# A change to a kernel

A Trainium2 kernel in Tile. Each change is traced through the code before it is run; then its result is given, and at the end why.

## The inputs

From the reference program:

~~~python
D_MODEL = 1024
BATCH = 1
SEQ = 256
DEPTH = 2
RET_HEADS = 4
RET_DK = 128
RET_DV = 128
RET_CHUNK = 128
ROPE_BASE = 10000.0
NSA_HEADS = 8
NSA_KV_GROUPS = 2
NSA_HPG = NSA_HEADS // NSA_KV_GROUPS
NSA_HD = 64
CMP_BLOCK = 32
CMP_STRIDE = 16
SLC_BLOCK = 64
N_SELECT = 8
FORCED_LOCAL = 2
FORCE_BONUS = 1.0e4
WINDOW = 512
Q_BLOCK = 128
HGRN_HEADS = 8
HGRN_DK = D_MODEL // HGRN_HEADS
HGRN_DV = D_MODEL // HGRN_HEADS
HGRN_CHUNK = 64
D_FF = -(-8 * D_MODEL // (3 * 256)) * 256
EPS = 1e-6
EVEN_SIZES = ([RET_HEADS * RET_DK] * 2 + [RET_HEADS * RET_DV] * 2 + [NSA_HEADS * NSA_HD]
              + [NSA_KV_GROUPS * NSA_HD] * 6 + [3 * NSA_HEADS])
EVEN_IN = sum(EVEN_SIZES)
EVEN_MIX = RET_HEADS * RET_DV + NSA_HEADS * NSA_HD
ODD_SIZES = [HGRN_HEADS * HGRN_DK] * 2 + [HGRN_HEADS * HGRN_DV] * 2
ODD_IN = sum(ODD_SIZES)
ODD_MIX = HGRN_HEADS * HGRN_DV
N_EVEN = (DEPTH + 1) // 2
N_ODD = DEPTH // 2
CHUNK = 64
N_A_LAYERS = DEPTH // 2
N_B_LAYERS = DEPTH - N_A_LAYERS
def setup_inputs(seed=0):
    out = dict(first_inputs(seed))
    for name, value in second_inputs(seed + 1).items():
        if name != "x":
            out[name + "_2"] = value
    return out
def setup_inputs(seed=0):
    import zlib
    import numpy as np
    out = dict(_drawn_inputs(seed))
    spreads = {}
    factors = {'cmp_pos_k': 8.0, 'a_subln_g_2': 8.0, 'b_rel_bias_2': 5.777}
    for name, (base, spread) in spreads.items():
        noise = np.random.default_rng([zlib.crc32(name.encode()), seed]).standard_normal(out[name].shape)
        drawn = base * np.exp(spread * noise) if base else spread * noise
        out[name] = __import__('jax').numpy.asarray(drawn.astype(out[name].dtype))
    for name, factor in factors.items():
        out[name] = (out[name] * factor).astype(out[name].dtype)
    return out
~~~

## The kernel

This version passes the check below. Parts that the changes do not touch are left out, as marked.

~~~python
import math
from contextlib import ExitStack
import numpy as np
import concourse.bass as bass
import concourse.tile as tile
from concourse import mybir
F32 = mybir.dt.float32
F32R = mybir.dt.float32r
AF = mybir.ActivationFunctionType
ALU = mybir.AluOpType
AX = mybir.AxisListType
PSUM = bass.MemoryType.PSUM
S = 256
D = 1024
FF = 2816
NFF = FF // 128
BIG = 1.0e30
HUGE = 3.0e38
ALPHA = 4.0 ** 0.25
NDEFER = 8
LAMBDA_INIT = 0.8 - 0.6 * math.exp(-0.3 * 0)
LEVELS = (1, 2, 4, 8, 16)
NLEV = len(LEVELS)
V_MIX, V_FFN, V_FIN, V_LNG, V_LNB, V_HG, V_SUB, V_LB, NVEC = 0, 16, 32, 40, 72, 104, 105, 106, 114
def _constants():
# ... lines 26 to 28 left out
    def rope(half, rep):
        inv = (f32(10000.0) ** (-np.arange(half, dtype=f32) / f32(half))).astype(f32)
        ang = (np.arange(S, dtype=f32)[:, None] * inv[None, :]).astype(f32)
        c, s = np.cos(ang).astype(f32).T, np.sin(ang).astype(f32).T
        return np.tile(c, (rep, 1)), np.tile(s, (rep, 1))
# ... lines 34 to 55 left out
    out["levmask"] = np.tile(lev.reshape(32, -1), (4, 1))
# ... lines 57 to 61 left out
_CONST = _constants()
_TABLES = ("cos_r", "sin_r", "cos_d", "sin_d", "dmat")
_COFF = {}
# ... lines 65 to 69 left out
NCONST = _n
def _fm(w):
    k, f = w.shape
    return np.ascontiguousarray(w.reshape(k // 128, 128, f // 128, 128).transpose(2, 1, 0, 3)).reshape(f // 128, 128, k)
def _out(w, early):
    f = _fm(w)
    n = 8 - early
    late = f[:, :, early * 128:].reshape(n, 8 // n, 128, n * 128).transpose(0, 2, 1, 3).reshape(n, 128, 1024)
    return f[:, :, :early * 128], late
def _tm(w, per):
    k, f = w.shape
    g = k // 128 // per
    return np.ascontiguousarray(w.reshape(g, per, 128, f).transpose(0, 2, 1, 3)).reshape(g, 128, per * f)
def _cols(v):
    return np.ascontiguousarray(v.reshape(-1, 128).T)
def layout(inp):
# ... lines 86 to 115 left out
    w1 = lambda n: a[n][0].reshape(2, 16, 64, 64).transpose(0, 2, 1, 3).reshape(128, 1024)
    pos = lambda n: np.tile(a[n][0].T, (2, 1))
# ... lines 118 to 143 left out
    wk = a["kv_w_2"]
# ... lines 145 to 151 left out
def model(tc, I, out, stop=99):
    with ExitStack() as es:
        _model(es, tc, I, out, stop)
def _model(es, tc, I, out, stop):
    nc = tc.nc
    V, A, T, G = nc.vector, nc.scalar, nc.tensor, nc.gpsimd
    def pool(name, bufs, **kw):
        return es.enter_context(tc.tile_pool(name=name, bufs=bufs, **kw))
    cst = pool("cst", 1)
    wr, wh, wl = pool("wr", 5), pool("wh", 6), pool("wl", 6)
    xp, hp, sp = pool("xp", 6), pool("hp", 6), pool("sp", 2)
    bp, wk = pool("bp", 13), pool("wk", 2)
    pa, pt = pool("pa", 3, space=PSUM), pool("pt", 5, space=PSUM)
    class State:
        def __init__(self):
            self.t = [None] * 4
        def pair(self, i):
            if self.t[i] is None:
                self.t[i] = xp.tile([128, 2, S], F32, tag="x", name="x")
            return self.t[i]
        def at(self, d, n):
            t = self.pair(d // 2)
            return t if n == 2 else t[:, d % 2:d % 2 + 1]
        def __getitem__(self, d):
            return self.t[d // 2][:, d % 2]
    vec = cst.tile([128, NVEC], F32, name="vec")
    nc.scalar.dma_start(out=vec, in_=I["vec"])
    X = State()
    nc.sync.dma_start(out=X.pair(0), in_=I["x"][:, 0:2])
    ident = cst.tile([128, 128], F32, name="ident")
    cs = cst.tile([128, NCONST - 128], F32, name="cs")
    def C(name):
        o, n = _COFF[name]
        return cs[:, o - 128:o - 128 + n]
    ones = cst.tile([128, 128], F32, name="ones")
    V.memset(ones, 1.0)
    mhalf = cst.tile([128, 16], F32, name="mhalf")
    V.memset(mhalf, -0.5)
    mcol = cst.tile([128, 1], F32, name="mcol")
    V.memset(mcol, 1.0 / D)
    ncol = cst.tile([128, 1], F32, name="ncol")
    V.memset(ncol, -1.0 / D)
    def weights(ap, n):
        raw = wr.tile([128, n], F32, tag="w", name="raw")
        nc.sync.dma_start(out=raw, in_=ap)
        hi = wh.tile([128, n], F32R, tag="w", name="hi")
        A.activation(hi, raw, AF.Copy)
        lo = wl.tile([128, n], F32R, tag="w", name="lo")
        V.tensor_tensor(out=lo, in0=raw, in1=hi.bitcast(F32), op=ALU.subtract)
        return hi, lo
    def mm3(ps, hi, lo, k, h, first, last):
        a, b = hi[:, k * 128:k * 128 + 128], lo[:, k * 128:k * 128 + 128]
        T.matmul(ps, a, h[0], start=first, stop=False, skip_group_check=True)
        T.matmul(ps, a, h[1], start=False, stop=False, skip_group_check=True)
        T.matmul(ps, b, h[0], start=False, stop=last, skip_group_check=True)
    PB = {"s0": 1, "s1": 1, "tr": 2, "po": 1}
    turn = [0]
    def bank():
        return pa.tile([128, 2, S], F32, tag="pa", name="pa")
    def att(tag, shape=(128, 512)):
        if tag == "sc":
            turn[0] ^= 1
            tag = f"s{turn[0]}"
        return pt.tile(list(shape), F32, tag=tag, name=tag, bufs=PB[tag])
    def big(name="b", dt=F32):
        return bp.tile([128, 2, S], dt, tag="big", name=name)
    def proj_fm(w, tiles, H, first=None):
        ps = bank()
        for j, f in enumerate(tiles):
            hi, lo = first[j] if first else weights(w[f], 1024)
            for k in range(8):
                mm3(ps[:, j], hi, lo, k, H[k], k == 0, k == 7)
        return ps
    def proj_tm(w, n, per, H):
        ps = [pa.tile([128, n], F32, tag="pa", name="pv") for t in range(2)]
        for g in range(8 // per):
            hi, lo = weights(w[g], per * n)
            for i in range(per):
                k = g * per + i
                a, b = hi[:, i * n:(i + 1) * n], lo[:, i * n:(i + 1) * n]
                for t in range(2):
                    xh, xl = H[k][0][:, t * 128:t * 128 + 128], H[k][1][:, t * 128:t * 128 + 128]
                    T.matmul(ps[t], xh, a, start=k == 0, stop=False)
                    T.matmul(ps[t], xh, b, start=False, stop=False)
                    T.matmul(ps[t], xl, a, start=False, stop=k == 7)
        return ps
    def hpair():
        return [hp.tile([128, 2, S + 2], F32R, tag=t, name=t) for t in ("hh", "hl")]
    def split(src, out, scale=None):
        h, l = out
        if scale is None:
            A.activation(h, src, AF.Copy)
            V.tensor_tensor(out=l, in0=src, in1=h.bitcast(F32), op=ALU.subtract)
        else:
            A.activation(h, src, AF.Copy, scale=scale)
            V.scalar_tensor_tensor(out=l, in0=src, scalar=scale, in1=h.bitcast(F32),
                                   op0=ALU.mult, op1=ALU.subtract)
    def split_pair(src, scale=None):
        h = hpair()
        split(src, [x[:, :, 0:S] for x in h], scale)
        return [(h[0][:, i, 0:S], h[1][:, i, 0:S]) for i in range(2)]
    class Acc:
        def __init__(self):
            self.t, self.src = None, []
        def add(self, src, d, n):
            if d < 4:
                self.src.append(src)
                if d == 2:
                    self.t = sp.tile([128, 2, S], F32, tag="acc", name="acc")
                    V.tensor_tensor(out=self.t, in0=self.src[0], in1=src, op=ALU.add)
                    self.src = []
            elif d == 4:
                V.tensor_tensor(out=self.t, in0=self.t, in1=src, op=ALU.add)
            else:
                self.src += [src[:, i] for i in range(n)]
        def total(self, ps, col=mcol):
            parts = [self.t[:, i] for i in range(2)] + self.src
            for i, p in enumerate(parts):
                for t in range(2):
                    T.matmul(ps[:, t:t + 1], p[:, t * 128:t * 128 + 128], col, start=i + t == 0,
                             stop=i == len(parts) - 1, skip_group_check=True)
    def square(src, n):
        sq = sp.tile([128, 2, S], F32, tag="sq", name="sq", bufs=4)[:, 0:n]
        A.activation(sq, src, AF.Square)
        return sq
    def rpow(v, n, eps):
        r = sp.tile([128, n], F32, tag="rp", name="rp", bufs=6)
        G.tensor_scalar(out=r, in0=v, scalar1=eps, scalar2=None, op0=ALU.add)
        G.tensor_tensor(out=r, in0=r, in1=mhalf[:, :n], op=ALU.pow)
        return r
    def spread(cols, ps):
        for i, c in enumerate(cols):
            for t in range(2):
                T.matmul(ps[:, i, t * 128:t * 128 + 128], c[:, t:t + 1].to_broadcast([128, 128]), ident,
                         start=True, stop=True)
    def rms_stats(acc, eps=1e-6):
        ps = att("po", (128, 2))
        acc.total(ps)
        v = sp.tile([128, 2], F32, tag="v2", name="v2", bufs=6)
        V.tensor_copy(v, ps)
        rt = rpow(v, 2, eps)
        pb = att("po", (128, 1, S))
        spread([rt], pb)
        rb = sp.tile([128, S], F32, tag="rb", name="rb", bufs=2)
        V.tensor_copy(rb, pb[:, 0])
        return rb, rt
    def prep(X, goff):
        acc, H = Acc(), []
        for d in range(8):
            if d % 2 == 0:
                hl = hpair()
            o = [x[:, d % 2, 0:S] for x in hl]
            split(X[d], o, vec[:, goff + d:goff + d + 1])
            H.append(o)
        for d in range(0, 8, 2):
            acc.add(square(X.pair(d // 2), 2), d, 2)
        rb, rt = rms_stats(acc)
        return H, rb, rt
    def two(ap, n=2):
        return ap.unsqueeze(1).to_broadcast([128, n, S])
    OUT = ((0, 2), (2, 2), (4, 2), (6, 1), (7, 1))
    def ffn(H, w1, w3, w2, rb):
        gs, acc = [], []
        def down(f0, f1, last):
            for o, (d0, n) in enumerate(OUT):
                if len(acc) <= o:
                    acc.append(att(("sc", "sc", "tr", "tr", "po")[o], (128, n, S)))
                for j in range(n):
                    hi, lo = weights(w2[d0 + j][:, f0 * 128:f1 * 128], (f1 - f0) * 128)
                    for k in range(f0, f1):
                        mm3(acc[o][:, j], hi, lo, k - f0, gs[k], k + j == 0, last and k == f1 - 1)
                if last:
                    yield d0, n, acc[o]
        def gate(p1, p3, n, bias=None, up=None):
            s = wk.tile([128, 2, S], F32, tag="ev", name="fs", bufs=4)[:, 0:n]
# ... lines 327 to 330 left out
            else:
                a = wk.tile([128, 2, S], F32, tag="ev", name="fa", bufs=4)
# ... lines 333 to 335 left out
            gg = wk.tile([128, 2, S], F32, tag="ev", name="fg", bufs=4)[:, 0:n]
# ... lines 337 to 341 left out
        def up(f0, f1, H):
            for f in range(f0, f1, 2):
                p1, p3 = bank(), bank()
                for j in range(2):
                    for ps, w in ((p1, w1), (p3, w3)):
                        hi, lo = weights(w[f + j], 1024)
                        for k in range(8):
                            mm3(ps[:, j], hi, lo, k, H[k], k == 0, k == 7)
                gg = gate(p1, p3, 2)
                g = [big("gh", F32R), big("gl", F32R)]
                split(gg, g)
                gs.extend((g[0][:, j], g[1][:, j]) for j in range(2))
        def deferred(f0, f1):
            for f in range(f0, f1):
                a, ab = H.project(w1, f)
                b, bb = H.project(w3, f)
                gg = gate(a.unsqueeze(1), b.unsqueeze(1), 1, ab, bb)
                if f % 2 == 0:
                    g = [big("gh", F32R), big("gl", F32R)]
                o = [x[:, f % 2] for x in g]
                split(gg[:, 0], o)
                gs.append(o)
# ... lines 364 to 371 left out
    def out_proj(w, M):
# ... lines 373 to 375 left out
        for i, (d0, n) in enumerate(OUT):
            ps = pa.tile([128, n, S], F32, tag="pa", name="pa") if i < 3 else att("sc", (128, n, S))
# ... lines 378 to 391 left out
    def residual(X, gen):
        Y = State()
        for d, n, ps in gen:
            V.tensor_tensor(out=Y.at(d, n), in0=ps, in1=X.at(d, n), op=ALU.add)
        return Y
    class Norm:
        def __init__(self, src, gen, idx, defer=True):
# ... lines 399 to 401 left out
            for d, n, ps in gen:
                z = wk.tile([128, 2, S], F32, tag="t2", name="z", bufs=3)[:, 0:n]
# ... lines 404 to 420 left out
            st = sp.tile([128, 4], F32, tag="st4", name="st4")
            V.tensor_copy(st, ps)
            m2 = sp.tile([128, 2], F32, tag="m2", name="m2")
            V.tensor_tensor(out=m2, in0=st[:, 0:2], in1=st[:, 0:2], op=ALU.mult)
            v0 = sp.tile([128, 2], F32, tag="v0", name="v0")
            V.tensor_tensor(out=v0, in0=st[:, 2:4], in1=m2, op=ALU.subtract)
            v = sp.tile([128, 2], F32, tag="v2", name="v2", bufs=6)
            V.tensor_scalar(out=v, in0=v0, scalar1=0.0, scalar2=None, op0=ALU.max)
            r = rpow(v, 2, 1e-5)
            mr = sp.tile([128, 2], F32, tag="mr", name="mr")
# ... lines 431 to 433 left out
            self.rm = wk.tile([128, 2, S], F32, tag="t2", name="rm", bufs=3)
            A.activation(self.rm, pb, AF.Copy)
        def normalize(self, need=True):
            self.Y, self.H = self.zg, []
            for i in range(4):
                y = self.zg.pair(i)
                c = wk.tile([128, 2, S], F32, tag="ev", name="c", bufs=4)
# ... lines 441 to 449 left out
        def project(self, w, f):
            ps = pa.tile([128, S + 2], F32, tag="pa", name="pd")
            hi, lo = weights(w[f], 1024)
            for k in range(8):
                mm3(ps, hi, lo, k, self.HD[k], k == 0, k == 7)
            c = sp.tile([128, 2], F32, tag="dc", name="dc", bufs=4)
            V.tensor_copy(c, ps[:, S:S + 2])
            t = wk.tile([128, S], F32, tag="y", name="y", bufs=3)
            V.tensor_tensor(out=t, in0=ps[:, 0:S], in1=self.rm[:, 0], op=ALU.mult)
            V.scalar_tensor_tensor(out=t, in0=self.rm[:, 1], scalar=c[:, 0:1], in1=t, op0=ALU.mult, op1=ALU.add)
            return t, c[:, 1:2]
    def finish(X):
        for i in range(4):
            nc.sync.dma_start(out=out[:, 2 * i:2 * i + 2], in_=X.pair(i))
    def transpose_to(ps, src):
        T.transpose(ps, src, ident)
    recent = [None]
    def rope_pair(ps, cc, ss, name):
        c2 = wk.tile([128, 2, S], F32, tag="ev", name="c2", bufs=4)
        s2 = wk.tile([128, 2, S], F32, tag="ev", name="s2", bufs=4)
        V.tensor_tensor(out=c2, in0=ps, in1=two(cc), op=ALU.mult)
        V.tensor_tensor(out=s2, in0=ps, in1=two(ss), op=ALU.mult)
        o = big(name)
        V.tensor_tensor(out=o[:, 0], in0=c2[:, 0], in1=s2[:, 1], op=ALU.subtract)
        recent[0] = V.tensor_tensor(out=o[:, 1], in0=s2[:, 0], in1=c2[:, 1], op=ALU.add)
        return o
    def load_table(i):
        t = big("tab")
        nc.sync.dma_start(out=t, in_=I["tables"][:, i * 512:(i + 1) * 512].rearrange("p (a b) -> p a b", a=2))
        return t
    def tables(tab, rb):
        t = big("rope")
        V.tensor_tensor(out=t, in0=tab, in1=two(rb), op=ALU.mult)
        return t[:, 0], t[:, 1]
    def head_norm(ps, k, eps, nh=4):
        ss = sp.tile([128, nh], F32, tag="hs", name="hs", bufs=6)
        for h in range(nh):
            j = wk.tile([128, 128], F32, tag="junk", name="junk")
            A.activation(j, ps[:, h * 128:h * 128 + 128], AF.Square, scale=math.sqrt(k / 128.0), accum_out=ss[:, h:h + 1])
        r = rpow(ss, nh, eps * k)
        on = wk.tile([128, nh, 128], F32, tag="t2", name="on", bufs=3)
        V.tensor_tensor(out=on, in0=ps.rearrange("p (h e) -> p h e", h=nh),
                        in1=r.unsqueeze(2).to_broadcast([128, nh, 128]), op=ALU.mult)
        return on
    def pv(po, h, at, v):
        hf, hh = divmod(h, 4)
        c = slice(hh * 128, hh * 128 + 128)
        i = h % 2
        o0, o1 = po[:, i * 128:i * 128 + 128], po[:, 256 + i * 128:384 + i * 128]
        T.matmul(o0, at[:, 0:128], v[2 * hf][:, c], start=True, stop=True)
        T.matmul(o1, at[:, 128:256], v[2 * hf][:, c], start=True, stop=False)
        T.matmul(o1, at[:, 256:384], v[2 * hf + 1][:, c], start=False, stop=True)
    hat = [cst.tile([128, 2, 384], F32, name=f"hat{i}") for i in range(3)]
    lmask = cst.tile([128, NLEV, 32], mybir.dt.uint8, name="lmask")
    lb = cst.tile([128, 8], F32, name="lb")
    om = cst.tile([128, 8], F32, name="om")
    lt = cst.tile([128, 256], F32, name="lt")
    vg = cst.tile([128, NVEC], F32, name="vg")
    gbs = [cst.tile([128, 3, 8, 2], F32R, name=f"gb{i}") for i in range(2)]
    lm0 = C("levmask")[:, NLEV * 32:]
    def late_constants():
        V.tensor_copy(lmask, C("levmask")[:, 0:NLEV * 32].rearrange("p (l c) -> p l c", l=NLEV))
        for a in hat:
            G.memset(a, 0.0)
        le = cst.tile([128, 8], F32, name="le")
        lg = vg[:, V_LB:V_LB + 8]
        V.tensor_tensor(out=le, in0=lg, in1=lg, op=ALU.subtract)
        A.activation(le, le, AF.Exp)
        V.reciprocal(lb, le)
        V.tensor_tensor(out=lb, in0=lb, in1=le, op=ALU.mult)
        V.tensor_tensor(out=lb, in0=lb, in1=lb, op=ALU.subtract)
        V.tensor_scalar(out=lb, in0=lb, scalar1=0.0, scalar2=None, op0=ALU.max)
        V.tensor_scalar(out=om, in0=lb, scalar1=-1.0, scalar2=1.0, op0=ALU.mult, op1=ALU.add)
        for i in range(3):
            for j, o in enumerate((V_LNG, V_LNB)):
                c = vg[:, o + 8 * i:o + 8 * i + 8]
                A.activation(gbs[0][:, i, :, j], c, AF.Copy)
                V.tensor_tensor(out=gbs[1][:, i, :, j], in0=c, in1=gbs[0].bitcast(F32)[:, i, :, j], op=ALU.subtract)
    def even_mixer(X):
        we = I["w_e"]
        first = [weights(we[4], 1024)]
        for i in range(1, 4):
            nc.sync.dma_start(out=X.pair(i), in_=I["x"][:, 2 * i:2 * i + 2])
        first.append(weights(we[5], 1024))
        nc.scalar.dma_start(out=ident, in_=I["const"][:, 0:128])
        H, rb, rt = prep(X, V_MIX)
        w1 = [big("w1").rearrange("p a b -> p (a b)") for i in range(4)]
        cw = cst.tile([128, 128], F32, name="cw")
        def late_loads(after):
            for t in [cs, cw, lt, vg] + w1:
                G.tensor_copy(t[:, 0:1], after)
            nc.scalar.dma_start(out=cw, in_=I["cmpw"][:, 2048:2176])
            for i in range(4):
                nc.scalar.dma_start(out=w1[i], in_=I["cmpw"][:, i * 512:(i + 1) * 512])
                w1[i] = w1[i].rearrange("p (l j) -> p l j", l=8)
            nc.scalar.dma_start(out=cs, in_=I["const"][:, 128:])
            nc.scalar.dma_start(out=vg, in_=I["vec"])
            nc.scalar.dma_start(out=lt, in_=I["lam"])
        pos = cw[:, 0:64].rearrange("p (v a l) -> p v a l", v=2, a=2)
        w2 = cw[:, 64:128]
        ps = proj_fm(we, (4, 5), H, first)
        kvc = big("kvc")
        V.tensor_tensor(out=kvc, in0=ps, in1=two(rb), op=ALU.mult)
        late_loads(kvc[:, 0, 0:1])
        ps = proj_tm(I["w_ev"], 280, 2, H)
        vsw, gates = [], cst.tile([128, 2, 24], F32, name="gates")
        for t in range(2):
            v = big("vsw").rearrange("p a b -> p (a b)")
            A.activation(v[:, 0:280], ps[t], AF.Copy, scale=rt[:, t:t + 1])
            th = sp.tile([128, 24], F32, tag="gt", name="gt")
            A.activation(th, v[:, 256:280], AF.Tanh, scale=0.5)
            V.tensor_scalar(out=gates[:, t], in0=th, scalar1=0.5, scalar2=0.5, op0=ALU.mult, op1=ALU.add)
            vsw.append(v)
        gv = gates.rearrange("p t (b g j) -> p t b g j", b=3, g=2)
        fl = [big("fl").rearrange("p g (n l) -> p g n l", l=16) for v in range(2)]
        for v in range(2):
            V.memset(fl[v][64:128, :, 15, :], 0.0)
        kv4 = kvc.rearrange("p v (n l) -> p v n l", l=16)
        for v in range(2):
            for a in range(2):
                n = 16 - a
                for g in range(2):
                    r = slice(64 * g, 64 * g + 64)
                    V.tensor_tensor(out=fl[v][64 * a:64 * a + 64, g, 0:n], in0=kv4[r, v, a:16],
                                    in1=pos[r, v, a].unsqueeze(1).to_broadcast([64, n, 16]), op=ALU.add)
# ... lines 575 to 578 left out
        sm = lambda nm, n=32: sp.tile([128, n], F32, tag=nm, name=nm, bufs=1)
        u, u2, u3, u4, u5 = (sm(f"gu{i}") for i in range(5))
        V.tensor_copy(u, ph)
        V.tensor_tensor(out=u2, in0=u, in1=u, op=ALU.mult)
        V.tensor_scalar(out=u3, in0=u2, scalar1=0.044715, scalar2=1.0, op0=ALU.mult, op1=ALU.add)
        V.tensor_tensor(out=u4, in0=u3, in1=u, op=ALU.mult)
        A.activation(u5, u4, AF.Tanh, scale=math.sqrt(2.0 / math.pi))
        ge = sm("ge")
        V.scalar_tensor_tensor(out=ge, in0=u5, scalar=1.0, in1=u, op0=ALU.add, op1=ALU.mult)
        pk = att("po", (128, 16))
        for g in range(2):
            T.matmul(pk[64 * g:64 * g + 64], w2[0:64], ge[0:64, 16 * g:16 * g + 16], start=True, stop=True)
        kcm = sm("kcm", 16)
        V.tensor_scalar(out=kcm, in0=pk, scalar1=0.5, scalar2=None, op0=ALU.mult)
        gx = cst.tile([128, 4, 32], F32, name="gx")
        V.tensor_scalar(out=gx[64:128], in0=ge[64:128].unsqueeze(1).to_broadcast([64, 4, 32]),
                        scalar1=0.5, scalar2=None, op0=ALU.mult)
        pv = att("po", (128, 64))
        T.matmul(pv, gx[64:128].rearrange("p a b -> p (a b)"), w2[64:128], start=True, stop=True)
        vbd = big("vbd").rearrange("p a (b c) -> p (a b) c", c=64)
        V.tensor_tensor(out=vbd, in0=pv.unsqueeze(1).to_broadcast([128, 8, 64]),
                        in1=C("blk8").unsqueeze(2).to_broadcast([128, 8, 64]), op=ALU.mult)
        rbq = sp.tile([128, S], F32, tag="rbq", name="rbq", bufs=1)
        V.tensor_scalar(out=rbq, in0=rb, scalar1=-0.125, scalar2=None, op0=ALU.mult)
        nq = []
        for p in range(2):
            ps = proj_fm(we, (6 + 2 * p, 7 + 2 * p), H)
            q = big("nq")
            V.tensor_tensor(out=q, in0=ps, in1=two(rbq), op=ALU.mult)
            nq += [q[:, 0], q[:, 1]]
        ps = proj_fm(we, (10, 11), H)
        ksw = big("ksw")
        V.tensor_tensor(out=ksw, in0=ps, in1=two(rb), op=ALU.mult)
        late_constants()
        pcs = [att("sc", (128, 2, 4, 16)) for g in range(2)]
        for g in range(2):
            r = slice(64 * g, 64 * g + 64)
            for t in range(2):
                for j in range(4):
                    T.matmul(pcs[g][:, t, j], nq[j][r, t * 128:t * 128 + 128], kcm[r], start=True, stop=True)
        sc = wk.tile([128, 2, 4, 2, 16], F32, tag="csc", name="csc", bufs=1)
        cm = C("cmpmask").rearrange("p (t n) -> p t n", t=2)
        for g in range(2):
            V.tensor_tensor(out=sc[:, :, :, g], in0=pcs[g], in1=cm.unsqueeze(2).to_broadcast([128, 2, 4, 16]),
                            op=ALU.add)
        mn = sp.tile([128, 16], F32, tag="cmn", name="cmn", bufs=1)
        scv = sc.rearrange("p t j g n -> p (t j g) n")
        V.tensor_reduce(out=mn, in_=scv, axis=AX.X, op=ALU.min)
        V.tensor_scalar(out=mn, in0=mn, scalar1=1e20, scalar2=None, op0=ALU.min)
        V.tensor_tensor(out=scv, in0=scv, in1=mn.unsqueeze(2).to_broadcast([128, 16, 16]), op=ALU.subtract)
        A.activation(scv, scv, AF.Exp, scale=-1.0)
        sm_ = sp.tile([128, 16], F32, tag="csm", name="csm", bufs=1)
        V.tensor_reduce(out=sm_, in_=scv, axis=AX.X, op=ALU.add)
        V.tensor_scalar(out=sm_, in0=sm_, scalar1=1e-30, scalar2=None, op0=ALU.max)
        rc = sp.tile([128, 2, 4, 2], F32, tag="crc", name="crc", bufs=1)
        V.reciprocal(rc.rearrange("p t j g -> p (t j g)"), sm_)
        for t in range(2):
            V.tensor_tensor(out=rc[:, t], in0=rc[:, t], in1=gv[:, t, 0].rearrange("p g j -> p j g"), op=ALU.mult)
        V.tensor_tensor(out=scv, in0=scv, in1=rc.rearrange("p t j g -> p (t j g)").unsqueeze(2).to_broadcast([128, 16, 16]),
                        op=ALU.mult)
        pct = att("tr", (128, S))
        for t in range(2):
            transpose_to(pct[:, t * 128:t * 128 + 128], sc[:, t].rearrange("p j g n -> p (j g n)"))
        pc = wk.tile([128, S], F32, tag="pc", name="pc", bufs=1)
        A.activation(pc, pct, AF.Copy)
        mask = C("causal")
        M = []
        def nsa_head(j, g):
            r = slice(64 * g, 64 * g + 64)
            e = [wk.tile([128, 384], F32, tag="e", name="e", bufs=5) for b in range(2)]
            m = sp.tile([128, 2, 2], F32, tag="nm", name="nm", bufs=6)
            for b in range(2):
                pp = att("sc", (128, 384))
                T.matmul(pp[:, 0:256], nq[j][r, 128:256], ksw[r, b], start=True, stop=True)
                T.matmul(pp[:, 256:384], nq[j][r, 0:128], ksw[r, b, 0:128], start=True, stop=True)
                V.tensor_tensor_reduce(out=e[b][:, 0:256], in0=pp[:, 0:256], in1=mask, scale=1.0, scalar=HUGE,
                                       op0=ALU.add, op1=ALU.min, accum_out=m[:, 1, b:b + 1])
                V.tensor_tensor_reduce(out=e[b][:, 256:384], in0=pp[:, 256:384], in1=mask[:, 128:256], scale=1.0, scalar=HUGE,
                                       op0=ALU.add, op1=ALU.min, accum_out=m[:, 0, b:b + 1])
            s = sp.tile([128, 2, 2], F32, tag="ns", name="ns", bufs=6)
            for b in range(2):
                A.activation(e[b][:, 0:256], e[b][:, 0:256], AF.Exp, scale=-1.0, bias=m[:, 1, b:b + 1],
                             accum_out=s[:, 1, b:b + 1])
                A.activation(e[b][:, 256:384], e[b][:, 256:384], AF.Exp, scale=-1.0, bias=m[:, 0, b:b + 1],
                             accum_out=s[:, 0, b:b + 1])
            rc = sp.tile([128, 2, 2], F32, tag="nr", name="nr", bufs=6)
            V.reciprocal(rc.rearrange("p a b -> p (a b)"), s.rearrange("p a b -> p (a b)"))
            V.tensor_tensor(out=rc, in0=rc, in1=gv[:, :, 1:3, g, j], op=ALU.mult)
            pT = []
            for b in range(2):
                V.tensor_scalar(out=e[b][:, 0:256], in0=e[b][:, 0:256], scalar1=rc[:, 1, b:b + 1], scalar2=None, op0=ALU.mult)
                V.tensor_scalar(out=e[b][:, 256:384], in0=e[b][:, 256:384], scalar1=rc[:, 0, b:b + 1], scalar2=None, op0=ALU.mult)
                pp = att("tr", (128, 384))
                transpose_to(pp[:, 0:128], e[b][:, 256:384])
                transpose_to(pp[:, 128:256], e[b][:, 0:128])
                transpose_to(pp[:, 256:384], e[b][:, 128:256])
                t = wk.tile([128, 384], F32, tag="pT", name="pT", bufs=5)
                A.activation(t, pp, AF.Copy)
                pT.append(t)
            return pT
        for j in range(4):
            pT = [nsa_head(j, g) for g in range(2)]
            po = att("po", (128, S))
            T.matmul(po, vbd[:, 2 * j:2 * j + 2].rearrange("p a c -> p (a c)"), pc, start=True, stop=False,
                     skip_group_check=True)
            for g in range(2):
                o = po[64 * g:64 * g + 64]
                for b in range(2):
                    c = b * 128 + g * 64
                    T.matmul(o, vsw[0][:, c:c + 64], pT[g][b][:, 0:256], start=False, stop=False, skip_group_check=True)
                    T.matmul(o[:, 128:256], vsw[1][:, c:c + 64], pT[g][b][:, 256:384], start=False, stop=b == 1,
                             skip_group_check=True)
            if j % 2 == 0:
                hl = hpair()
            o = [x[:, j % 2, 0:S] for x in hl]
            split(po, o)
            M.append(o)
        tab = [load_table(i) for i in (0, 2, 3)]
        cc, ss = tables(tab[0], rb)
# ... lines 698 to 701 left out
        for t in range(2):
            v = wk.tile([128, 4, 128], F32, tag="ev", name="rv0", bufs=4)
            A.activation(v, ps[t].rearrange("p (h e) -> p h e", h=4), AF.Copy, scale=rt[:, t:t + 1])
            m = sp.tile([128, 4], F32, tag="vm", name="vm", bufs=6)
            V.tensor_reduce(out=m, in_=v, axis=AX.X, op=ALU.add)
# ... lines 707 to 712 left out
        at = []
        for h in range(4):
# ... lines 715 to 721 left out
            a = wk.tile([128, 384], F32, tag="pT", name="at", bufs=5)
# ... lines 723 to 726 left out
        for p in range(2):
            ps = proj_fm(we, (2 * p, 2 * p + 1), H)
            u = wk.tile([128, 2, S], F32, tag="ev", name="u", bufs=4)
            V.tensor_tensor(out=u, in0=ps, in1=two(rb), op=ALU.mult)
            th = wk.tile([128, 2, S], F32, tag="ev", name="th", bufs=4)
# ... lines 732 to 744 left out
        for p in range(2):
# ... lines 746 to 749 left out
            z = wk.tile([128, 2, S], F32, tag="t2", name="z", bufs=3)
# ... lines 751 to 753 left out
    X = residual(X, even_mixer(X))
# ... lines 755 to 757 left out
    X = residual(X, ffn(H, I["w1_0"], I["w3_0"], I["w2_0"], rb))
    if stop == 2:
        return finish(X)
    def odd_mixer(X):
        H, rb, rt = prep(X, V_MIX + 8)
        fs, ks = [], []
        def fproj(p):
            ps = proj_fm(I["w_of"], (2 * p, 2 * p + 1), H)
            fp = wk.tile([128, 2, S], F32, tag="ev", name="fp", bufs=4)
# ... lines 767 to 776 left out
        v, M, ats = [], [], {}
        def vproj(hf):
            ps = proj_tm(I["w_ov"][hf], 512, 2, H)
            for t in range(2):
                c = big("hv").rearrange("p a b -> p (a b)")
                A.activation(c, ps[t], AF.Copy, scale=rt[:, t:t + 1])
                v.append(c)
        qs = []
        def qproj(p):
            ps = proj_fm(I["w_oq"], (2 * p, 2 * p + 1), H)
            u = wk.tile([128, 2, S], F32, tag="ev", name="u", bufs=4)
            V.tensor_tensor(out=u, in0=ps, in1=two(rb), op=ALU.mult)
            sg = wk.tile([128, 2, S], F32, tag="ev", name="sg", bufs=4)
# ... lines 790 to 797 left out
        def levels(p):
# ... lines 799 to 802 left out
            dg = wk.tile([128, 4, 32], F32, tag="dgs", name="dgs")
            for L in (1, 2, 4, 8, 16, 32, 64, 128):
                if L > 1:
# ... lines 806 to 816 left out
                    if L < 128:
                        nd = wk.tile([128, 256], F32, tag=f"dec{p % 2}", name="dec", bufs=2)
# ... lines 819 to 864 left out
        def close(p):
# ... lines 866 to 870 left out
            u = wk.tile([128, 2, S], F32, tag="ev", name="u", bufs=4)
            V.tensor_tensor(out=u, in0=ps, in1=two(rb), op=ALU.mult)
            sg = wk.tile([128, 2, S], F32, tag="ev", name="sg", bufs=4)
# ... lines 874 to 878 left out
            z = wk.tile([128, 2, S], F32, tag="t2", name="z", bufs=3)
# ... lines 880 to 884 left out
    X = residual(X, odd_mixer(X))
# ... lines 886 to 888 left out
    X = residual(X, ffn(H, I["w1_1"], I["w3_1"], I["w2_1"], rb))
    if stop == 4:
        return finish(X)
    def diff_mixer(X):
        H, rb, rt = prep(X, V_FIN)
        l2 = cst.tile([128, 2, 64], F32, name="l2")
        lv = lt.rearrange("p (a b d) -> p a b d", a=2, b=2)
        V.tensor_tensor(out=l2, in0=lv[:, :, 0], in1=lv[:, :, 1], op=ALU.mult)
        ls = cst.tile([128, 2], F32, name="ls2")
        V.tensor_reduce(out=ls, in_=l2, axis=AX.X, op=ALU.add)
        A.activation(ls, ls, AF.Exp)
        nlam = cst.tile([128, 1], F32, name="nlam")
        V.tensor_tensor(out=nlam, in0=ls[:, 1:2], in1=ls[:, 0:1], op=ALU.subtract)
        V.tensor_scalar(out=nlam, in0=nlam, scalar1=-LAMBDA_INIT, scalar2=None, op0=ALU.add)
        sg = cst.tile([128, 1], F32, name="sg")
        V.tensor_scalar(out=sg, in0=vg[:, V_SUB:V_SUB + 1], scalar1=1.0 - LAMBDA_INIT, scalar2=None, op0=ALU.mult)
        rbq = sp.tile([128, S], F32, tag="rbq", name="rbq", bufs=1)
        V.tensor_scalar(out=rbq, in0=rb, scalar1=-0.125, scalar2=None, op0=ALU.mult)
# ... lines 907 to 909 left out
        mask = C("chunkmask")
        v, M = [], []
        def vproj(hf):
            ps = proj_tm(I["w_av"][hf], 512, 2, H)
            for t in range(2):
                c = big("av").rearrange("p a b -> p (a b)")
                A.activation(c, ps[t], AF.Copy, scale=rt[:, t:t + 1])
                v.append(c)
        def head(h, qr, kr):
            e = [wk.tile([128, 384], F32, tag="e", name="e", bufs=5) for m in range(2)]
            nm = sp.tile([128, 2, 2], F32, tag="nm", name="nm", bufs=6)
            s = sp.tile([128, 2, 2], F32, tag="ns", name="ns", bufs=6)
            for m in range(2):
                i = 2 * (h % 2) + m
                r = slice(32 * i, 32 * i + 32)
                pp = att("sc", (128, 384))
                for half in range(2):
                    T.matmul(pp[:, 0:256], qr[r, half, 128:256], kr[r, half], start=half == 0, stop=half == 1)
                for half in range(2):
                    T.matmul(pp[:, 256:384], qr[r, half, 0:128], kr[r, half, 0:128], start=half == 0, stop=half == 1)
                V.tensor_tensor_reduce(out=e[m][:, 0:256], in0=pp[:, 0:256], in1=mask, scale=1.0, scalar=HUGE,
                                       op0=ALU.add, op1=ALU.min, accum_out=nm[:, 1, m:m + 1])
                V.tensor_tensor_reduce(out=e[m][:, 256:384], in0=pp[:, 256:384], in1=mask[:, 128:256], scale=1.0,
                                       scalar=HUGE, op0=ALU.add, op1=ALU.min, accum_out=nm[:, 0, m:m + 1])
                A.activation(e[m][:, 0:256], e[m][:, 0:256], AF.Exp, scale=-1.0, bias=nm[:, 1, m:m + 1],
                             accum_out=s[:, 1, m:m + 1])
                A.activation(e[m][:, 256:384], e[m][:, 256:384], AF.Exp, scale=-1.0, bias=nm[:, 0, m:m + 1],
                             accum_out=s[:, 0, m:m + 1])
            rc = sp.tile([128, 2, 2], F32, tag="nr", name="nr", bufs=6)
            V.reciprocal(rc.rearrange("p a b -> p (a b)"), s.rearrange("p a b -> p (a b)"))
            V.tensor_scalar(out=rc[:, :, 1], in0=rc[:, :, 1], scalar1=nlam, scalar2=None, op0=ALU.mult)
            for t, c in ((1, slice(0, 256)), (0, slice(256, 384))):
                V.tensor_scalar(out=e[0][:, c], in0=e[0][:, c], scalar1=rc[:, t, 0:1], scalar2=None, op0=ALU.mult)
                V.scalar_tensor_tensor(out=e[0][:, c], in0=e[1][:, c], scalar=rc[:, t, 1:2], in1=e[0][:, c],
                                       op0=ALU.mult, op1=ALU.add)
            pp = att("tr", (128, 384))
            transpose_to(pp[:, 0:128], e[0][:, 256:384])
            transpose_to(pp[:, 128:256], e[0][:, 0:128])
            transpose_to(pp[:, 256:384], e[0][:, 128:256])
            at = wk.tile([128, 384], F32, tag="pT", name="at", bufs=5)
            A.activation(at, pp, AF.Copy)
            return at
        ats = {}
        def heads(p):
            qr = rope_pair(proj_fm(I["w_aqk"], (2 * p, 2 * p + 1), H), cq, sq_, "aq")
            kr = rope_pair(proj_fm(I["w_aqk"], (8 + 2 * p, 9 + 2 * p), H), ck, sk, "ak")
            ats[p] = [head(2 * p + i, qr, kr) for i in range(2)]
        def close(p):
            po = att("po")
            for i in range(2):
                pv(po, 2 * p + i, ats[p][i], v)
            on = head_norm(po, 1.0, 1e-5)
            pf = att("tr", (128, 2, S))
            for i in range(2):
                for t in range(2):
                    transpose_to(pf[:, i, t * 128:t * 128 + 128], on[:, 2 * t + i])
            M.extend(split_pair(pf, sg))
# ... lines 967 to 986 left out
    def chunk_mixer(ln):
        v, M, hl = [], [], []
        def vproj(hf, H):
            ps = proj_tm(I["w_bv"][hf], 512, 2, H)
            for t in range(2):
                c = big("bv").rearrange("p a b -> p (a b)")
                A.activation(c, ps[t], AF.Copy)
                v.append(c)
        def head(h, q, k, bias):
            r = slice(64 * (h % 2), 64 * (h % 2) + 64)
            e = wk.tile([128, 384], F32, tag="e", name="e", bufs=5)
            nm = sp.tile([128, 2], F32, tag="nm", name="nm", bufs=6)
            s = sp.tile([128, 2], F32, tag="ns", name="ns", bufs=6)
            pp = att("sc", (128, 384))
            T.matmul(pp[:, 0:256], q[r, 128:256], k[r], start=True, stop=True)
            T.matmul(pp[:, 256:384], q[r, 0:128], k[r, 0:128], start=True, stop=True)
            for t, c, b in ((1, slice(0, 256), bias), (0, slice(256, 384), bias[:, 128:256])):
                V.tensor_tensor_reduce(out=e[:, c], in0=pp[:, c], in1=b, scale=1.0, scalar=-HUGE,
                                       op0=ALU.add, op1=ALU.max, accum_out=nm[:, t:t + 1])
            ng = sp.tile([128, 2], F32, tag="ng", name="ng", bufs=6)
            V.tensor_scalar(out=ng, in0=nm, scalar1=-1.0, scalar2=None, op0=ALU.mult)
            for t, c in ((1, slice(0, 256)), (0, slice(256, 384))):
                A.activation(e[:, c], e[:, c], AF.Exp, bias=ng[:, t:t + 1], accum_out=s[:, t:t + 1])
            rc = sp.tile([128, 2], F32, tag="nr", name="nr", bufs=6)
            V.reciprocal(rc, s)
            for t, c in ((1, slice(0, 256)), (0, slice(256, 384))):
                V.tensor_scalar(out=e[:, c], in0=e[:, c], scalar1=rc[:, t:t + 1], scalar2=None, op0=ALU.mult)
            pp = att("tr", (128, 384))
            transpose_to(pp[:, 0:128], e[:, 256:384])
            transpose_to(pp[:, 128:256], e[:, 0:128])
            transpose_to(pp[:, 256:384], e[:, 128:256])
            at = wk.tile([128, 384], F32, tag="pT", name="at", bufs=5)
            A.activation(at, pp, AF.Copy)
            return at
        def pair(p, q, k):
            for i in range(2):
                bias = big("bias")
                nc.sync.dma_start(out=bias, in_=I["bias"][:, 4 * p + 2 * i:4 * p + 2 * i + 2])
                G.memset(bias[0:64, :, 192:256], -BIG)
                ats[p, i] = [head(4 * p + 2 * i + j, q[:, i], k[:, i], bias[:, j]) for j in range(2)]
        def combine(p, i, ats):
            po = att("po", (128, S))
            for j in range(2):
                h, at = 4 * p + 2 * i + j, ats[j]
                o = po[64 * j:64 * j + 64]
                hf, c = divmod(64 * h, 512)
                T.matmul(o, v[2 * hf][:, c:c + 64], at[:, 0:256], start=True, stop=False, skip_group_check=True)
                T.matmul(o[:, 128:256], v[2 * hf + 1][:, c:c + 64], at[:, 256:384], start=False, stop=True,
                         skip_group_check=True)
            if i == 0:
                hl[:] = hpair()
            o = [x[:, i, 0:S] for x in hl]
            split(po, o)
            M.append(o)
        ats, H, last = {}, [], {}
        def normalize(i):
            with tc.issue_after(last[0].ins):
                H.extend(ln.normalize())
        def heads(p):
            k, q = big("bk"), big("bq")
            if p < 2:
                for j in range(2):
# ... lines 1049 to 1059 left out
        def close(p):
            for i in range(2):
                combine(p, i, ats[p, i])
# ... lines 1063 to 1072 left out
def kernel(**inputs):
# ... lines 1074 to 1077 left out
    I = {n: nc.dram_tensor(n, a.shape, mybir.dt.from_np(a.dtype), kind="ExternalInput").ap()
         for n, a in arrays.items()}
    out = nc.dram_tensor("out", (128, 8, S), F32, kind="ExternalOutput").ap()
# ... lines 1081 to 1086 left out
~~~

## The check

Each version is built for the chip and then run in the instruction-level simulator with its race detector on. The run must end, and the outputs must be finite and agree with the reference within bounds. A version can fail by a data race, a semaphore race, a deadlock, NaN or inf, wrong values, a read of memory that it has not written, or a refusal by the build. The simulator fills memory that was never written with NaN and refuses most reads of bytes that still belong to an earlier tile. Tile gives a tile its slot at its first write; tiles of one tag take their slots in the order in which the code first writes them, while other ready work may be reordered; a deadlock over slots is found when the kernel is built.

## Change 1, to the kernel above

~~~diff
--- before.py
+++ after.py
@@ -177,7 +177,7 @@
     vec = cst.tile([128, NVEC], F32, name="vec")
     nc.scalar.dma_start(out=vec, in_=I["vec"])
     X = State()
-    nc.sync.dma_start(out=X.pair(0), in_=I["x"][:, 0:2])
+    X.pair(0)
     ident = cst.tile([128, 128], F32, name="ident")
     cs = cst.tile([128, NCONST - 128], F32, name="cs")
     def C(name):
@@ -508,6 +508,8 @@
     gbs = [cst.tile([128, 3, 8, 2], F32R, name=f"gb{i}") for i in range(2)]
     lm0 = C("levmask")[:, NLEV * 32:]
     def late_constants():
+        nc.sync.dma_start(out=vg, in_=I["vec"])
+        nc.sync.dma_start(out=lt, in_=I["lam"])
         V.tensor_copy(lmask, C("levmask")[:, 0:NLEV * 32].rearrange("p (l c) -> p l c", l=NLEV))
         for a in hat:
             G.memset(a, 0.0)
@@ -528,30 +530,24 @@
     def even_mixer(X):
         we = I["w_e"]
         first = [weights(we[4], 1024)]
-        for i in range(1, 4):
+        for i in range(4):
             nc.sync.dma_start(out=X.pair(i), in_=I["x"][:, 2 * i:2 * i + 2])
         first.append(weights(we[5], 1024))
         nc.scalar.dma_start(out=ident, in_=I["const"][:, 0:128])
         H, rb, rt = prep(X, V_MIX)
         w1 = [big("w1").rearrange("p a b -> p (a b)") for i in range(4)]
         cw = cst.tile([128, 128], F32, name="cw")
-        def late_loads(after):
-            for t in [cs, cw, lt, vg] + w1:
-                G.tensor_copy(t[:, 0:1], after)
-            nc.scalar.dma_start(out=cw, in_=I["cmpw"][:, 2048:2176])
-            for i in range(4):
-                nc.scalar.dma_start(out=w1[i], in_=I["cmpw"][:, i * 512:(i + 1) * 512])
-                w1[i] = w1[i].rearrange("p (l j) -> p l j", l=8)
-            nc.scalar.dma_start(out=cs, in_=I["const"][:, 128:])
-            nc.scalar.dma_start(out=vg, in_=I["vec"])
-            nc.scalar.dma_start(out=lt, in_=I["lam"])
         pos = cw[:, 0:64].rearrange("p (v a l) -> p v a l", v=2, a=2)
         w2 = cw[:, 64:128]
         ps = proj_fm(we, (4, 5), H, first)
         kvc = big("kvc")
         V.tensor_tensor(out=kvc, in0=ps, in1=two(rb), op=ALU.mult)
-        late_loads(kvc[:, 0, 0:1])
         ps = proj_tm(I["w_ev"], 280, 2, H)
+        nc.sync.dma_start(out=cw, in_=I["cmpw"][:, 2048:2176])
+        for i in range(4):
+            nc.sync.dma_start(out=w1[i], in_=I["cmpw"][:, i * 512:(i + 1) * 512])
+            w1[i] = w1[i].rearrange("p (l j) -> p l j", l=8)
+        nc.sync.dma_start(out=cs, in_=I["const"][:, 128:])
         vsw, gates = [], cst.tile([128, 2, 24], F32, name="gates")
         for t in range(2):
             v = big("vsw").rearrange("p a b -> p (a b)")
@@ -595,7 +591,7 @@
                         scalar1=0.5, scalar2=None, op0=ALU.mult)
         pv = att("po", (128, 64))
         T.matmul(pv, gx[64:128].rearrange("p a b -> p (a b)"), w2[64:128], start=True, stop=True)
-        vbd = big("vbd").rearrange("p a (b c) -> p (a b) c", c=64)
+        vbd = wk.tile([128, 8, 64], F32, tag="t2", name="vbd", bufs=3)
         V.tensor_tensor(out=vbd, in0=pv.unsqueeze(1).to_broadcast([128, 8, 64]),
                         in1=C("blk8").unsqueeze(2).to_broadcast([128, 8, 64]), op=ALU.mult)
         rbq = sp.tile([128, S], F32, tag="rbq", name="rbq", bufs=1)
@@ -643,51 +639,53 @@
         A.activation(pc, pct, AF.Copy)
         mask = C("causal")
         M = []
-        def nsa_head(j, g):
-            r = slice(64 * g, 64 * g + 64)
-            e = [wk.tile([128, 384], F32, tag="e", name="e", bufs=5) for b in range(2)]
-            m = sp.tile([128, 2, 2], F32, tag="nm", name="nm", bufs=6)
+        def nsa_heads(j):
+            e = [[wk.tile([128, 384], F32, tag="e", name="e", bufs=5) for b in range(2)] for g in range(2)]
+            m = [sp.tile([128, 2, 2], F32, tag="nm", name="nm", bufs=6) for g in range(2)]
             for b in range(2):
-                pp = att("sc", (128, 384))
-                T.matmul(pp[:, 0:256], nq[j][r, 128:256], ksw[r, b], start=True, stop=True)
-                T.matmul(pp[:, 256:384], nq[j][r, 0:128], ksw[r, b, 0:128], start=True, stop=True)
-                V.tensor_tensor_reduce(out=e[b][:, 0:256], in0=pp[:, 0:256], in1=mask, scale=1.0, scalar=HUGE,
-                                       op0=ALU.add, op1=ALU.min, accum_out=m[:, 1, b:b + 1])
-                V.tensor_tensor_reduce(out=e[b][:, 256:384], in0=pp[:, 256:384], in1=mask[:, 128:256], scale=1.0, scalar=HUGE,
-                                       op0=ALU.add, op1=ALU.min, accum_out=m[:, 0, b:b + 1])
-            s = sp.tile([128, 2, 2], F32, tag="ns", name="ns", bufs=6)
-            for b in range(2):
-                A.activation(e[b][:, 0:256], e[b][:, 0:256], AF.Exp, scale=-1.0, bias=m[:, 1, b:b + 1],
-                             accum_out=s[:, 1, b:b + 1])
-                A.activation(e[b][:, 256:384], e[b][:, 256:384], AF.Exp, scale=-1.0, bias=m[:, 0, b:b + 1],
-                             accum_out=s[:, 0, b:b + 1])
-            rc = sp.tile([128, 2, 2], F32, tag="nr", name="nr", bufs=6)
-            V.reciprocal(rc.rearrange("p a b -> p (a b)"), s.rearrange("p a b -> p (a b)"))
-            V.tensor_tensor(out=rc, in0=rc, in1=gv[:, :, 1:3, g, j], op=ALU.mult)
+                pps = [att("sc", (128, 384)) for g in range(2)]
+                for q, k, c in ((1, 2, slice(0, 256)), (0, 1, slice(256, 384))):
+                    for g in range(2):
+                        r = slice(64 * g, 64 * g + 64)
+                        T.matmul(pps[g][:, c], nq[j][r, 128 * q:128 * q + 128], ksw[r, b, 0:128 * k], start=True, stop=True)
+                for g in range(2):
+                    for t, c, mk in ((1, slice(0, 256), mask), (0, slice(256, 384), mask[:, 128:256])):
+                        V.tensor_tensor_reduce(out=e[g][b][:, c], in0=pps[g][:, c], in1=mk, scale=1.0, scalar=HUGE,
+                                               op0=ALU.add, op1=ALU.min, accum_out=m[g][:, t, b:b + 1])
             pT = []
-            for b in range(2):
-                V.tensor_scalar(out=e[b][:, 0:256], in0=e[b][:, 0:256], scalar1=rc[:, 1, b:b + 1], scalar2=None, op0=ALU.mult)
-                V.tensor_scalar(out=e[b][:, 256:384], in0=e[b][:, 256:384], scalar1=rc[:, 0, b:b + 1], scalar2=None, op0=ALU.mult)
-                pp = att("tr", (128, 384))
-                transpose_to(pp[:, 0:128], e[b][:, 256:384])
-                transpose_to(pp[:, 128:256], e[b][:, 0:128])
-                transpose_to(pp[:, 256:384], e[b][:, 128:256])
-                t = wk.tile([128, 384], F32, tag="pT", name="pT", bufs=5)
-                A.activation(t, pp, AF.Copy)
-                pT.append(t)
+            for g in range(2):
+                s = sp.tile([128, 2, 2], F32, tag="ns", name="ns", bufs=6)
+                for b in range(2):
+                    for t, c in ((1, slice(0, 256)), (0, slice(256, 384))):
+                        A.activation(e[g][b][:, c], e[g][b][:, c], AF.Exp, scale=-1.0, bias=m[g][:, t, b:b + 1],
+                                     accum_out=s[:, t, b:b + 1])
+                rc = sp.tile([128, 2, 2], F32, tag="nr", name="nr", bufs=6)
+                V.reciprocal(rc.rearrange("p a b -> p (a b)"), s.rearrange("p a b -> p (a b)"))
+                V.tensor_tensor(out=rc, in0=rc, in1=gv[:, :, 1:3, g, j], op=ALU.mult)
+                pT.append([])
+                for b in range(2):
+                    for t, c in ((1, slice(0, 256)), (0, slice(256, 384))):
+                        V.tensor_scalar(out=e[g][b][:, c], in0=e[g][b][:, c], scalar1=rc[:, t, b:b + 1], scalar2=None,
+                                        op0=ALU.mult)
+                    pp = att("tr", (128, 384))
+                    transpose_to(pp[:, 0:128], e[g][b][:, 256:384])
+                    transpose_to(pp[:, 128:256], e[g][b][:, 0:128])
+                    transpose_to(pp[:, 256:384], e[g][b][:, 128:256])
+                    t = wk.tile([128, 384], F32, tag="pT", name="pT", bufs=5)
+                    A.activation(t, pp, AF.Copy)
+                    pT[g].append(t)
             return pT
         for j in range(4):
-            pT = [nsa_head(j, g) for g in range(2)]
+            pT = nsa_heads(j)
             po = att("po", (128, S))
             T.matmul(po, vbd[:, 2 * j:2 * j + 2].rearrange("p a c -> p (a c)"), pc, start=True, stop=False,
                      skip_group_check=True)
-            for g in range(2):
-                o = po[64 * g:64 * g + 64]
-                for b in range(2):
-                    c = b * 128 + g * 64
-                    T.matmul(o, vsw[0][:, c:c + 64], pT[g][b][:, 0:256], start=False, stop=False, skip_group_check=True)
-                    T.matmul(o[:, 128:256], vsw[1][:, c:c + 64], pT[g][b][:, 256:384], start=False, stop=b == 1,
-                             skip_group_check=True)
+            for b in range(2):
+                for v, q, c in ((0, slice(0, 256), slice(0, 256)), (1, slice(128, 256), slice(256, 384))):
+                    for g in range(2):
+                        cv = b * 128 + g * 64
+                        T.matmul(po[64 * g:64 * g + 64, q], vsw[v][:, cv:cv + 64], pT[g][b][:, c], start=False,
+                                 stop=b + v == 2, skip_group_check=True)
             if j % 2 == 0:
                 hl = hpair()
             o = [x[:, j % 2, 0:S] for x in hl]
@@ -1026,13 +1024,11 @@
                 ats[p, i] = [head(4 * p + 2 * i + j, q[:, i], k[:, i], bias[:, j]) for j in range(2)]
         def combine(p, i, ats):
             po = att("po", (128, S))
-            for j in range(2):
-                h, at = 4 * p + 2 * i + j, ats[j]
-                o = po[64 * j:64 * j + 64]
-                hf, c = divmod(64 * h, 512)
-                T.matmul(o, v[2 * hf][:, c:c + 64], at[:, 0:256], start=True, stop=False, skip_group_check=True)
-                T.matmul(o[:, 128:256], v[2 * hf + 1][:, c:c + 64], at[:, 256:384], start=False, stop=True,
-                         skip_group_check=True)
+            for kt, q, ca in ((0, slice(0, 256), slice(0, 256)), (1, slice(128, 256), slice(256, 384))):
+                for j in range(2):
+                    hf, c = divmod(64 * (4 * p + 2 * i + j), 512)
+                    T.matmul(po[64 * j:64 * j + 64, q], v[2 * hf + kt][:, c:c + 64], ats[j][:, ca], start=kt == 0,
+                             stop=kt == 1, skip_group_check=True)
             if i == 0:
                 hl[:] = hpair()
             o = [x[:, i, 0:S] for x in hl]
~~~

### Trace

1. Inventory, in diff order.
 - Setup: the DMA into `X.pair(0)` becomes a bare `X.pair(0)`.
 - `late_constants`: two sync DMAs are added, into `vg` and `lt`.
 - `even_mixer` head: the X loop is now `range(4)`. `late_loads` goes, with its GpSimd writes to `cs, cw, lt, vg` and `w1` and its scalar-queue DMAs. Sync DMAs into `cw`, `w1[0..3]` and `cs` follow `proj_tm(I["w_ev"], ...)`.
 - `vbd` moves from tag "big" (13 slots) to tag "t2" (3 slots) in `wk`.
 - `nsa_head(j, g)` becomes `nsa_heads(j)`: tags e, nm, ns, nr, pT, PSUM s0/s1 and tr, with the two groups interleaved.
 - The `po` matmul loop in the NSA part is reordered to b, v, g.
 - `combine` in `chunk_mixer` is reordered to kt, then j.

2. Is any part of X read before it is loaded? `X.pair(0)` only creates the tile. The loop `for i in range(4)` runs i=0: `I["x"][:, 0:2]`, i=1: `2:4`, i=2: `4:6`, i=3: `6:8`, and all of it stands before `prep(X, V_MIX)`, whose `split(X[d], ...)` is the first reader. The state passed to `even_mixer(X)` is the same object. All eight feature blocks have a writer, and Tile tracks the DMA against the readers.

3. Who writes `cw`, `w1`, `cs` before use? `pos = cw[:, 0:64]` and `w2 = cw[:, 64:128]` are only views. The DMA of columns 2048:2176 fills all 128 columns of `cw`. The first printed reader is the `fl` addition with `pos`, after the DMA. Each `w1[i]` takes 512 columns into a 512-column view and is then rearranged to `p l j`, as before. Its consumer is in lines 575 to 578, left out, but those lines come later in the code. `cs` is filled by `I["const"][:, 128:]`. The first printed reads are `C("blk8")`, then `C("levmask")` and `C("cmpmask")`, all later. `lm0` is a view taken earlier and reads nothing.

4. Did the removed GpSimd copies guard anything? They wrote column 0 of each destination from `kvc`, delaying the loads. The destinations `cs`, `cw`, `lt` and `vg` are single constants without a previous owner. The loads no longer wait for `kvc`, which changes timing only.

5. `vg` and `lt`: is there a reader before the new DMAs? The new lines open `late_constants`, which is called once after `ksw`. `lg = vg[:, V_LB:V_LB + 8]` and the `gbs` loop follow inside the same function. `prep(X, V_MIX)` reads `vec`, not `vg`. `lt` is read in `diff_mixer` through `lv`, and `vg[:, V_SUB...]` there as well. Shapes match the removed DMAs: `[128, NVEC]` and `[128, 256]`. The closure names are defined above the function. This place closes on those lines.

6. Can the "big" slots fill up? First writes in order: kvc 1, w1 4 (total 5), vsw 2 (7), fl 2 (9), nq 2 (11), ksw 1 (12). `vbd` was the thirteenth and has left, so 12 of 13 are taken even if none is released. The sync DMAs into `w1` find free slots and cannot block the weight DMAs queued behind them.

7. `vbd` in "t2": `[128, 8, 64]` F32 is 2048 bytes per partition, equal to the `[128, 2, 256]` tiles of that tag, so the slot does not grow. It is the first printed t2 tile of the kernel. Its last reader is the matmul at j=3. The next t2 tiles are `on` and `z` in the retention part, after that matmul in the code. Even the fourth such tile waits only on earlier work. The slice `vbd[:, 2 * j:2 * j + 2]` is 128 columns contiguous, the same operand as before.

8. Scores in `nsa_heads`. For each b, `pps` takes two `att("sc")` tiles; `turn` toggles, so g=0 and g=1 hold opposite tags s0 and s1, one bank each. The first tuple is q=1, k=2, columns 0:256: lhsT `nq[j][r, 128:256]`, rhs `ksw[r, b, 0:256]`. The second is q=0, k=1, columns 256:384: lhsT `0:128`, rhs `0:128`. These are the old operands.

9. Do the interleaved row tiles collide? g=0 uses partitions 0-63 and g=1 uses 64-127, so these matmuls may run together. The Trainium skill's PSUM page says that different row tiles may not write one bank at once. Here `pps[0]` and `pps[1]` are separate live tiles, hence separate banks. At b=1 the s-tag slot is given again only after the VectorE reads of b=0, and those reads wait on the matmuls. An even number of calls per b keeps each group on its own bank within the loop. The second `start=True` in a bank clears bits over finished data only; nothing accumulates there.

10. Slots of "e": first writes are e[0][0], e[1][0], e[0][1], e[1][1], four of five. At j=1 the first takes the fifth slot; the second needs e[0][0] of j=0, released by its transposes, which precede in the code and need only "tr" (2 banks) and pT. No later work is needed for that release.

11. Slots of pT: j=0 uses four, j=1 the fifth, then a slot released by the `po` matmuls of j=0. Those are earlier in the code and depend on `po`, `vbd`, `pc`, `vsw` and the four pT tiles only. nm takes 2 per j of 6, ns and nr 2 per j of 6. No cycle over slots appears.

12. Values: t=1 goes with columns 0:256 for `m[g][:, 1, b]`, the exp, `s[:, 1, b]` and `rc[:, 1, b]`; t=0 with 256:384. `gv[:, :, 1:3, g, j]` is unchanged. `s` is filled in all four columns before `reciprocal`. `pT[g].append(t)` stores the tile, because `t` is rebound to it after the inner loop has ended. So `pT[g][b]` is right.

13. `po` accumulation. The `vbd` matmul starts 128 partitions by 256 columns with `start=True`. Then b=0: v=0 for g=0,1 on q=0:256, v=1 for g=0,1 on q=128:256 with pT columns 256:384; b=1 repeats it. The stop is at `b + v == 2`, only the last pair. All use K=128, thus one row tile; the two g are column tiles on partitions 0-63 and 64-127. The PSUM page allows different column tiles on disjoint partitions of one bank. Each partition receives the same four terms in the same order as before.

14. Do the loop names damage later code? `v`, `q`, `c` are rebound in `even_mixer`. `v` was already an integer from `for v in range(2)`, and the retention loop rebinds it with `v = wk.tile(...)`. Lines 698 to 701 are left out and not guessed at.

15. `combine`: kt=0 gives j=0 and then j=1 with `start=True` on partitions 0:64 and 64:128. The PSUM page limits the clearing to the quadrants written, so j=1's start leaves quadrants 0 and 1 alone. kt=1 then adds onto columns 128:256 with set bits. `v[2 * hf + kt]` gives the old tiles; at p=3, i=1, j=1, h=15, 64*15=960 gives hf=1, c=448, within 512. Columns 0:128 receive only kt=0, the causal half, as before.

16. Forecast: no fault was met in any hunk. The riskiest new access is the pair of concurrently runnable row-tile matmuls into `pps[0]` and `pps[1]`; `pps = [att("sc", (128, 384)) for g in range(2)]` with the toggling tag puts them in different banks. The version is expected to pass, with a small remainder for slot release around the left-out lines.

Verdict before the run: it passes the check (chance of passing: 90 in 100).

### Result

The version passed the check.

## Why change 1 passed

A near version read memory that it had not written, or went out of bounds:

~~~text
RuntimeError: Attempt to read data for sbuf tensor cs_93 (id: 9) accessed memory that's uninitialized
~~~

From that version to this one (the hunks that bear on the fault; 5 others are left out):

~~~diff
--- before.py
+++ after.py
@@ -548,4 +548,5 @@
             nc.sync.dma_start(out=w1[i], in_=I["cmpw"][:, i * 512:(i + 1) * 512])
             w1[i] = w1[i].rearrange("p (l j) -> p l j", l=8)
+        nc.sync.dma_start(out=cs, in_=I["const"][:, 128:])
         vsw, gates = [], cst.tile([128, 2, 24], F32, name="gates")
         for t in range(2):
@@ -606,5 +607,4 @@
         V.tensor_tensor(out=ksw, in0=ps, in1=two(rb), op=ALU.mult)
         late_constants()
-        nc.sync.dma_start(out=cs, in_=I["const"][:, 128:])
         pcs = [att("sc", (128, 2, 4, 16)) for g in range(2)]
         for g in range(2):
~~~

The change could most easily have broken at the load of `cs`, since the removed `late_loads` used to issue it. Here `nc.sync.dma_start(out=cs, in_=I["const"][:, 128:])` stands after `proj_tm(I["w_ev"], 280, 2, H)` and before every printed compute read of the table. The first of those reads are `C("blk8")` for `vbd`, then `C("levmask")` inside `late_constants`, then `C("cmpmask")` and `C("causal")`.

The near version issued the same DMA only after `late_constants()`. Its `C("blk8")` read and the `lmask` copy therefore came first in the code, on a constant tile that nothing had written. The message names the tensor, `cs_93`, and calls its memory uninitialized; it names no instruction. The `vbd` read is the first printed. The deciding rule comes from the check and the message: most reads, these two VectorE reads among them, must have an earlier writer of those bytes, through the same tile. Tile orders a read behind a write already issued in the code, not behind one that comes later.

The other new placements keep the same order: `cw` is loaded before the `pos` reads, and `vg` and `lt` are loaded at the top of `late_constants`. The regrouped score matmuls write two separate tiles, tags `s0` and `s1`, so their row tiles share no bank.

The trace in hindsight. The forecast was right. Step 3 decided it: it places the `cs` DMA before `C("blk8")`, `C("levmask")` and `C("cmpmask")`. The near version broke that order for the first two; its DMA still stood before `C("cmpmask")`. Step 6 has one false count: "`vbd` was the thirteenth". Recounted in code order, kvc 1, w1 4, vsw 2 and fl 2 make nine, so `vbd` was the tenth of thirteen; its sum of twelve remaining tiles is right. Step 3 left the readers of `w1` to lines left out, and step 14 did the same for later uses of rebound names; the pass settles both for the simulator. It also settles the slot doubt of step 16. Behaviour of the concurrent row tiles on a chip is not run; it rests on the PSUM page's bank rule.

To carry over. When a helper that loads a constant table is removed and its DMAs are placed elsewhere, list every read of the table, including reads through an accessor such as `C(...)` and inside called functions, and check that the new DMA precedes the first one in the code.
